# A change to a kernel

A Trainium2 kernel in Tile. Each change is traced through the code before it is run; then its result is given, and at the end why.

## The inputs

From the reference program:

~~~python
D_MODEL = 1024
BATCH = 1
SEQ = 512
DEPTH = 2
GRID_W = 64
N_MEM = 256
HEAD_DIM = 64
NA_HEADS = 6
NA_KH = 8
NA_KW = 16
DIL_PAIRS = ((128, 1), (512, 4), (2048, 16))
DIL_HEADS_PER_GROUP = 2
DIL_HEADS = 6
MEM_HEADS = 4
D_A = 384
D_B = 384
D_B_OUT = 128
D_M = 256
N_BRANCH = 3
D_IN = 3 * D_A + 3 * D_B + D_M + N_BRANCH * D_MODEL
D_FF = 2816
CONV_W = 3
Q_BLOCK = 128
RMS_EPS = 1e-6
NEG_INF = -1e30
kernel_name = 'hybrid_na_dilated_mem_encoder'
_drawn_inputs = setup_inputs
def setup_inputs(seed: int = 0) -> dict:
    key = jax.random.key(seed)
    ks = jax.random.split(key, 20)
    f32 = jnp.float32
    def nrm(k, shape, scale):
        return jax.random.normal(k, shape, f32) * scale
    def gain(k, shape):
        return 1.0 + 0.05 * jax.random.normal(k, shape, f32)
    return {
        'x': nrm(ks[0], (BATCH, SEQ, D_MODEL), 1.0),
        'mem': nrm(ks[1], (BATCH, N_MEM, D_MODEL), 1.0),
        'mem_norm_g': gain(ks[2], (D_MODEL,)),
        'g_pre_mix': gain(ks[3], (DEPTH, D_MODEL)),
        'w_in': nrm(ks[4], (DEPTH, D_MODEL, D_IN), D_MODEL ** -0.5),
        'rpb_na': nrm(ks[5], (DEPTH, NA_HEADS, 2 * NA_KH - 1, 2 * NA_KW - 1), 0.5),
        'w_mem_kv': nrm(ks[6], (DEPTH, D_MODEL, 2 * D_M), D_MODEL ** -0.5),
        'b_gate': nrm(ks[7], (DEPTH, N_BRANCH, D_MODEL), 0.1),
        'w_br_a': nrm(ks[8], (DEPTH, D_A, D_MODEL), D_A ** -0.5),
        'w_br_b': nrm(ks[9], (DEPTH, D_B_OUT, D_MODEL), D_B_OUT ** -0.5),
        'w_br_m': nrm(ks[10], (DEPTH, D_M, D_MODEL), D_M ** -0.5),
        'w_out': nrm(ks[11], (DEPTH, D_MODEL, D_MODEL), D_MODEL ** -0.5),
        'g_post_mix': gain(ks[12], (DEPTH, D_MODEL)),
        'g_pre_ffn': gain(ks[13], (DEPTH, D_MODEL)),
        'w_up': nrm(ks[14], (DEPTH, D_MODEL, 2 * D_FF), D_MODEL ** -0.5),
        'conv_w': nrm(ks[15], (DEPTH, CONV_W, 2 * D_FF), CONV_W ** -0.5),
        'conv_b': nrm(ks[16], (DEPTH, 2 * D_FF), 0.02),
        'w_down': nrm(ks[17], (DEPTH, D_FF, D_MODEL), D_FF ** -0.5),
        'g_post_ffn': gain(ks[18], (DEPTH, D_MODEL)),
    }
def setup_inputs(seed=0):
    import zlib
    import numpy as np
    out = dict(_drawn_inputs(seed))
    spreads = {}
    factors = {}
    for name, (base, spread) in spreads.items():
        noise = np.random.default_rng([zlib.crc32(name.encode()), seed]).standard_normal(out[name].shape)
        drawn = base * np.exp(spread * noise) if base else spread * noise
        out[name] = __import__('jax').numpy.asarray(drawn.astype(out[name].dtype))
    for name, factor in factors.items():
        out[name] = (out[name] * factor).astype(out[name].dtype)
    return out
~~~

## The kernel

This version passes the check below. Parts that the changes do not touch are left out, as marked.

~~~python
import heapq
import concourse.bass as bass
import concourse.tile as tile
from concourse import mybir
from concourse._compat import with_exitstack
F32 = mybir.dt.float32
F32R = mybir.dt.float32r
AF = mybir.ActivationFunctionType
ALU = mybir.AluOpType
AX = mybir.AxisListType
D_MODEL = 1024
SEQ = 512
GRID_W = 64
N_MEM = 256
# ... lines 15 to 17 left out
KD = D_MODEL // 128
NIN = 44
NFF = D_FF // 128
RMS_EPS = 1e-6
BIG = 1e30
HALVES = (slice(0, 256), slice(256, 512))
FULL = slice(0, 512)
FIRST = (0, 3, 6, 1, 4, 7)
# ... lines 26 to 36 stand in the diff
    def __init__(self, tc):
        self.tc, self.nc = tc, tc.nc
        self.clk, self.seq = 0.0, 0
        self.jobs, self.waiting, self.flags = [], [], set()
        self.prev, self.busy = None, False
    def pe(self, inst, cost):
        ins = inst.ins
        if self.prev is not None:
            self.tc.add_manual_dep(ins, self.prev.name, ORDER, reason="issue order")
        self.prev = ins
        self.clk += cost
    def spawn(self, gen, delay=0.0):
        self.seq += 1
        heapq.heappush(self.jobs, (self.clk + delay, self.seq, gen))
    def _step(self):
        due, _, gen = heapq.heappop(self.jobs)
        self.clk = max(self.clk, due)
# ... lines 54 to 63 left out
        if isinstance(got, str):
            if got in self.flags:
                self.spawn(gen)
            else:
                self.waiting.append((got, gen))
# ... lines 69 to 73 left out
    def give(self, flag):
        self.flags.add(flag)
        for f, gen in [w for w in self.waiting if w[0] == flag]:
            self.spawn(gen)
        self.waiting = [w for w in self.waiting if w[0] != flag]
    def need(self, *flags):
# ... lines 80 to 85 stand in the diff
    nc = tc.nc
# ... lines 87 to 93 stand in the diff
    ps_mm = ctx.enter_context(tc.tile_pool(name="ps_mm", bufs=3, space=bass.MemoryType.PSUM))
    ps_s = ctx.enter_context(tc.tile_pool(name="ps_s", bufs=2, space=bass.MemoryType.PSUM))
    ps_t = ctx.enter_context(tc.tile_pool(name="ps_t", bufs=2, space=bass.MemoryType.PSUM))
    ps_o = ctx.enter_context(tc.tile_pool(name="ps_o", bufs=1, space=bass.MemoryType.PSUM))
    uid, last_copy, last_act, crit, last_lo = [0], [None], [None], [None], {}
    wv = Woven(tc)
    def nm(s):
        uid[0] += 1
        return f"{s}_{uid[0]}"
    def big(dt=F32R, shape=(128, 512)):
        return mp.tile(list(shape), dt, tag="m", name=nm("m"))
# ... lines 105 to 111 stand in the diff
        return tp.tile(list(shape), F32, tag=tag, name=nm(tag), bufs=bufs)
    def smalls(n=2):
        return sp.tile([128, n], F32, tag="st", name=nm("st"))
    def mmbank(shape=(128, 512)):
        return ps_mm.tile(list(shape), F32, tag="mm", name=nm("mm"))
    def sbank(shape=(128, 512)):
        return ps_s.tile(list(shape), F32, tag="s", name=nm("s"))
    def tbank(shape=(128, 512)):
        return ps_t.tile(list(shape), F32, tag="pt", name=nm("pt"))
    def obank(p=64):
# ... lines 122 to 128 stand in the diff
        for k in range(0, KD, 2):
            nc.sync.dma_start(out=xs[k // 4][:, k % 4:k % 4 + 2, half], in_=xT[:, k:k + 2, half])
# ... lines 131 to 137 stand in the diff
    nc.gpsimd.memset(ones, 1.0)
    zero = const.tile([128, 8], F32, name="zero")
    nc.gpsimd.memset(zero, 0.0)
    ident = const.tile([128, 128], F32, name="ident")
    nc.gpsimd.dma_start(out=ident, in_=c_ident)
    vec = const.tile([128, depth, V_N], F32, name="vec")
# ... lines 144 to 146 left out
    mask = const.tile([128, 3, 256], F32, name="mask")
    tab0 = const.tile([128, 2, 515], F32, name="tab0")
    tab1 = const.tile([128, 2, 256], F32, name="tab1")
    def behind(ins, other):
# ... lines 151 to 157 stand in the diff
        nc.sync.dma_start(out=raw, in_=src)
        if slot is None:
            hi = wp.tile([128, K, C], F32R, tag="whi", name=nm("whi"), bufs=2)
            lo = wp.tile([128, K, C], F32R, tag="wlo", name=nm("wlo"), bufs=2)
            with tc.high_priority(offset=-WPRI):
                split(raw, hi, lo, eng)
            behind(last_copy[0], after)
            return [(hi[:, k, :], lo[:, k, :]) for k in range(K)]
        n = 512 // C
        w = []
        for k in range(0, K, n):
            c = min(n, K - k)
            hi, lo = slot(F32R, (128, c, C)), slot(F32R, (128, c, C))
            split(raw[:, k:k + c, :], hi, lo, eng)
            w += [(hi[:, i, :], lo[:, i, :]) for i in range(c)]
        return w
    def mm(ps, a, b, first, last, cost):
        wv.pe(nc.tensor.matmul(ps, a, b, start=first, stop=last), cost)
    def mm3(ps, a, b, first, last, n=512):
        (ah, al), (bh, bl) = a, b
        cost = max(n, 256) / 2400.0
        mm(ps, ah, bh, first, False, cost)
        mm(ps, ah, bl, False, False, cost)
        mm(ps, al, bh, False, last, cost)
    def transposes(ps, srcs):
        for i, s in enumerate(srcs):
            wv.pe(nc.tensor.transpose(ps[:, 128 * i:128 * i + 128], s, ident), 0.11)
    def linear(ps, w, rhs, cols=FULL, c0=0, k0=0, total=None):
        n = len(w)
        total = total or n
        for k in range(n):
# ... lines 189 to 219 stand in the diff
        transposes(ps, srcs)
        hi, lo = slot(), slot()
        split(ps, hi, lo)
# ... lines 223 to 233 stand in the diff
    def rstd_job(accs, n, box):
        nb = n // 128
        bank = tbank((128, n + nb))
        pr, pt = bank[:, 0:n], bank[:, n:n + nb]
        for i, a in enumerate(accs):
            for b in range(nb):
# ... lines 240 to 256 stand in the diff
        yield from rstd_job(acc if isinstance(acc, list) else [acc[:, half]], 256, box)
        for k in range(KD):
            normed(x[k][:, half], vec[:, l, goff + k:goff + k + 1], box[0], hs[k][0][:, half], hs[k][1][:, half],
                   G if k in LOG[l > 0 and goff == V_PRE] else V)
        crit[0] = last_copy[0]
# ... lines 262 to 276 stand in the diff
                nc.sync.dma_start(out=out[:, k, half], in_=x[k][:, half])
        if then is not None:
            yield 9.0
            yield from then(i)
    def h_tiles():
        return [(htile(), htile()) for _ in range(KD)]
    def mem_norm_job(l, hm, slot):
# ... lines 284 to 288 left out
        acc = small("h32", 4)
# ... lines 290 to 292 left out
        box = []
        yield from rstd_job([acc], N_MEM, box)
        for k in range(KD):
            t = slot(F32R, (128, 2, N_MEM))
            normed(raws[k], mg[:, k:k + 1], box[0], t[:, 0, :], t[:, 1, :])
            hm.append((t[:, 0, :], t[:, 1, :]))
        yield 1.2
        wv.give(f"mem{l}")
    def mem_v_job(l, vT, vm):
# ... lines 302 to 327 stand in the diff
    def group_banks():
        return [mmbank(), mmbank(), sbank(), sbank(), obank(128), tbank()]
    def run_group(grp, hs, half, flag, cols=None):
        if flag:
# ... lines 332 to 334 left out
        for i in range(0, len(ws), 2):
            for k in range(n):
                rhs = [t[:, half] for t in hs[k]]
                for w, ps in zip(ws[i:i + 2], pss[i:i + 2]):
                    mm3(ps[:, cols or half], w[k], rhs, k == 0, k == n - 1, 256)
                wv.tick()
    def proj(l, m, hs, after=None):
        w = weights(w_in[l, m], KD, 128, after=after)
# ... lines 343 to 381 stand in the diff
        return bass.AP(ap.tensor, ap.offset, [list(ap.ap[0]), [16, 2], [64, 8], [1, 16]])
    def a_bias(l, h):
        n01, n2r = ytile((128, 2, 256)), ytile((128, 2, 256))
        raw = n2r[:, 1, :]
        behind(nc.gpsimd.dma_start(out=raw, in_=rpb[l, h]).ins, last_lo.get(G))
        neg = (n01[:, 0, :], n01[:, 1, :], n01[:, 1, :], n2r[:, 0, :])
        for c, n in ((0, neg[0]), (1, neg[1]), (2, neg[3])):
            nc.gpsimd.tensor_sub(n, mask[:, c, :], raw)
        return neg
# ... lines 391 to 438 stand in the diff
        return ap.rearrange("p (j r) -> p r j", r=4)
    def r3(t):
        return t.rearrange("p (r j) -> p r j", r=4)
# ... lines 442 to 471 stand in the diff
        P, S1 = [], ytile((128, 2, 256))
        for c2 in range(2):
            r = 2 * cp + c2
# ... lines 475 to 528 stand in the diff
        q, (kt2, kl) = qm[pr][h % 2], km[pr]
        P = []
        for qp in range(2):
# ... lines 532 to 556 stand in the diff
        neg = a_bias(l, 0)
        for h in range(NA_HEADS):
            yield f"va{l}.{h // 2}"
            nxt = a_bias(l, h + 1) if h + 1 < NA_HEADS else None
            wv.spawn(a_head_job(l, h, qkva, neg, oa))
            neg = nxt
            yield STEP_A
        for g in range(3):
            yield f"vb{l}.{g}"
# ... lines 566 to 572 stand in the diff
            yield f"ob{l}.{sl}"
        yield f"qm{l}"
        for h in range(MEM_HEADS):
            wv.spawn(m_head_job(l, h, qm, km, vm, om))
            yield STEP_M
    def gated(l, br, m, hs, wbr, c0, ob, acc):
# ... lines 579 to 604 stand in the diff
        n0 = KD - n_half
        total = len(rhs)
        def one(m, ps, parts, cols, first):
            k0 = 0
            for w in parts:
                w = w()
                linear(ps, w, rhs, cols, 0, k0, total)
                k0 += len(w)
            post_norm_tile(l, goff, m, ps, og, acc, cols, first)
        for m in range(n0):
            one(m, mmbank(), w_of(m, None), FULL, m == 0)
        ws = {m: [p() for p in w_of(m, m - n0)] for m in range(n0, KD)}
        if mid is not None:
            mid()
        for i, half in enumerate(HALVES):
            order = list(range(n0, KD) if i == 0 else range(KD - 1, n0 - 1, -1))
            while order:
                n = 2 if n0 == 0 and i == 0 and len(order) == KD else 1
                pair, order = order[:n], order[n:]
                pss = [mmbank((128, 256)) for _ in pair]
                run_group(([sum(ws[m], []) for m in pair], pss), rhs, half, None, slice(0, 256))
                for m, ps in zip(pair, pss):
                    post_norm_tile(l, goff, m, ps, og, acc, half, n0 == 0 and len(order) + len(pair) == KD and m == pair[0])
            wv.spawn(end_job(l, goff, og, acc, acc2, i, None if then is None else (lambda i: then(acc2, i)), lat[i]))
# ... lines 629 to 639 stand in the diff
    gw = group_weights([w_in[0, m] for m in FIRST[:2]], (V, G))
    load_x(HALVES[1])
    wv.need(f"h0.{V_PRE}.0")
    with tc.issue_after(last_copy[0]):
        sqs = first_squares(HALVES[1])
# ... lines 645 to 650 left out
    km, vm = [], []
    for l in range(depth):
# ... lines 653 to 660 left out
        for pr in range(3):
# ... lines 662 to 674 left out
        acc = [None] * KD
# ... lines 676 to 686 left out
        for m in range(KD):
            if m % 2 == 0:
                wb = weights(w_brm[l, m // 2], 2, 256, big)
            gated(l, 2, m, hs, wb, 128 * (m % 2), om, acc)
            hi, lo = big(), big()
            split(acc[m], hi, lo)
# ... lines 693 to 699 stand in the diff
        for i in range(2):
            run_group((gw, pss), hs, HALVES[i], f"h{l}.{V_PREF}.{i}")
        fs, fence, n = [], crit[0], 0
        for j in range(NFF):
            ys = []
            for half in range(2):
                m = j + NFF * half
                if m in up:
                    ps = pss[up.index(m)]
                else:
                    n += 1
                    w = weights(w_up[l, m], KD, 128, after=fence if n <= 2 else None)
# ... lines 712 to 720 stand in the diff
            return [lambda p0=p0, pn=pn: weights(w_down[l, m, :, p0:p0 + pn, :], pn, 128,
                                                 htile if i is not None and (i == 1 or p0 == 16) else None)
                    for p0, pn in ((0, 8), (8, 8), (16, 6))]
        if l == depth - 1:
# ... lines 725 to 727 left out
        else:
            hm, km, vm = [], [], []
            wv.spawn(mem_norm_job(l + 1, hm, htile))
            box, pre = [], []
            def then(a, i, l=l, box=box):
                if i == 0:
                    box.extend(h_tiles())
# ... lines 735 to 745 stand in the diff
                    gw.extend(group_weights([w_in[l + 1, FIRST[m]]], [G if GEN[m] == 'G' else V]))
                wv.give(f"gw{l + 1}")
            sublayer_end(l, V_POSTF, w_of, fs, 1, then, (1.4, LAT1), lambda: wv.spawn(kv_ahead()))
            wv.need(f"kv{l + 1}")
# ... lines 750 to 754 left out
def _consts():
    import numpy as np
    f32 = np.float32
    ident = np.eye(128, dtype=f32)
# ... lines 759 to 770 left out
    tab0 = np.empty((128, 2, 515), f32)
    tab1 = np.empty((128, 2, 2, 128), f32)
# ... lines 773 to 780 left out
def _layout(inputs):
# ... lines 782 to 784 left out
    def tiles(w, c):
        d, n = w.shape[1:]
        return np.ascontiguousarray(w.reshape(L, d // 128, 128, n // c, c).transpose(0, 3, 2, 1, 4))
    def cols(v):
        return v.reshape(L, -1, 128)
# ... lines 790 to 793 left out
    vec = np.concatenate([cols(g["g_pre_mix"]), cols(g["g_post_mix"]), cols(g["g_pre_ffn"]), cols(g["g_post_ffn"]),
# ... lines 795 to 801 left out
    a["w_kv"] = tiles(g["w_mem_kv"], 128)
# ... lines 803 to 805 left out
    a["w_out"] = tiles(g["w_out"], 128)
# ... lines 807 to 812 left out
def kernel(**inputs):
# ... lines 814 to 820 left out
    arrays, args = {}, []
    for name in _INS:
        a = laid[name]
        arrays[f"in_{name}_dram"] = a
        args.append(nc.dram_tensor(f"in_{name}_dram", a.shape, _mybir.dt.from_np(a.dtype), kind="ExternalInput").ap())
# ... lines 826 to 831 left out
~~~

## The check

Each version is built for the chip and then run in the instruction-level simulator with its race detector on. The run must end, and the outputs must be finite and agree with the reference within bounds. A version can fail by a data race, a semaphore race, a deadlock, NaN or inf, wrong values, a read of memory that it has not written, or a refusal by the build. The simulator fills memory that was never written with NaN and refuses most reads of bytes that still belong to an earlier tile. Tile gives a tile its slot at its first write; tiles of one tag take their slots in the order in which the code first writes them, while other ready work may be reordered; a deadlock over slots is found when the kernel is built.

## Change 1, to the kernel above

~~~diff
--- before.py
+++ after.py
@@ -26,11 +26,13 @@
 ORDER = mybir.DependencyInfo(mybir.DependencyClass.NoSync, mybir.DependencyReason.DATA)
 V_PRE, V_POST, V_PREF, V_POSTF, V_BG, V_CW, V_CB = 0, 8, 16, 24, 32, 56, 188
 V_N = 232
-LAT_QK, LAT_SM, LAT_T, LAT_V, LAT_T2 = 1.0, 4.5, 1.5, 1.0, 0.6
-STEP_A, STEP_B, STEP_M = 9.0, 12.0, 8.0
+LAT_QK, LAT_SM, LAT_T, LAT_V, LAT_T2 = 1.0, 4.5, 1.5, 2.0, 0.6
+STEP_A, STEP_B, STEP_M = 9.0, 9.0, 5.5
 SQG, LOG, GEN, KVE, NH = {0: (), 1: ()}, {0: (), 1: ()}, 'GGVGVG', 'VVGG', 1
 SD1 = 4.0
 WPRI = 0
+MARGIN = 0.3
+MEM_ORDER = (0, 1, 2, 3)
 PRI = {}
 KVD, GWD, NG, LAT1 = 7.3, 1.0, 2, 12.0
 class Woven:
@@ -80,6 +82,19 @@
         for f in flags:
             while f not in self.flags:
                 self._step()
+class Counted:
+    def __init__(self, engine, wv, fixed, rate):
+        self.engine, self.wv, self.fixed, self.rate, self.t = engine, wv, fixed, rate, 0.0
+    def __getattr__(self, name):
+        op = getattr(self.engine, name)
+        def issue(*args, **kw):
+            out = kw["out"] if "out" in kw else args[0]
+            n = 1
+            for d in out.shape[1:]:
+                n *= d
+            self.t = max(self.t, self.wv.clk) + self.fixed + n * self.rate
+            return op(*args, **kw)
+        return issue
 @with_exitstack
 def tile_hybrid_encoder(ctx, tc, xT, memT, memg, vecs, rpb, w_in, w_kv, w_bra, w_brb, w_brm,
                         w_out, w_up, w_down, c_ident, c_mask, c_tab0, c_tab1, out):
@@ -87,7 +102,7 @@
     depth = w_in.shape[0]
     const = ctx.enter_context(tc.tile_pool(name="const", bufs=1))
     wp = ctx.enter_context(tc.tile_pool(name="wp", bufs=3))
-    mp = ctx.enter_context(tc.tile_pool(name="mp", bufs=38))
+    mp = ctx.enter_context(tc.tile_pool(name="mp", bufs=35))
     hp = ctx.enter_context(tc.tile_pool(name="hp", bufs=16))
     tp = ctx.enter_context(tc.tile_pool(name="tp", bufs=2))
     sp = ctx.enter_context(tc.tile_pool(name="sp", bufs=12))
@@ -105,7 +120,7 @@
     def htile(dt=F32R, shape=(128, 512)):
         return hp.tile(list(shape), dt, tag="h", name=nm("h"))
     def ktile(dt=F32R, shape=(128, 512)):
-        return tp.tile(list(shape), dt, tag="ka", name=nm("ka"), bufs=6)
+        return tp.tile(list(shape), dt, tag="ka", name=nm("ka"), bufs=9)
     def ytile(shape=(128, 512)):
         return tp.tile(list(shape), F32, tag="y", name=nm("y"), bufs=8)
     def small(tag, bufs, shape=(128, 256)):
@@ -122,7 +137,11 @@
         return ps_o.tile([p, 512], F32, tag="o", name=nm("o"))
     def f32(ap):
         return ap.bitcast(F32)
-    V, G = nc.vector, nc.gpsimd
+    G = nc.gpsimd
+    ACT, V = Counted(nc.scalar, wv, 0.1, 0.8e-3), Counted(nc.vector, wv, 0.065, 1.05e-3)
+    DUP, MDUP = G, G
+    def ready(least):
+        return max(least, max(ACT.t, V.t) - wv.clk + MARGIN)
     xs = [const.tile([128, 4, 512], F32, name=f"x{i}") for i in range(2)]
     x = [xs[k // 4][:, k % 4, :] for k in range(KD)]
     def load_x(half):
@@ -131,7 +150,7 @@
     load_x(HALVES[0])
     eps = const.tile([128, 1], F32, name="eps")
     nc.gpsimd.memset(eps, RMS_EPS)
-    nc.scalar.activation(smalls(1), eps, AF.Sqrt)
+    ACT.activation(smalls(1), eps, AF.Sqrt)
     mean = const.tile([128, 1], F32, name="mean")
     nc.gpsimd.memset(mean, 1.0 / D_MODEL)
     ones = const.tile([128, 128], F32, name="ones")
@@ -151,7 +170,7 @@
         if other is not None and ins is not other:
             tc.add_manual_dep(ins, other.name, ORDER, reason="issue order")
     def split(src, hi, lo, eng=None):
-        last_copy[0] = nc.scalar.copy(hi, src).ins
+        last_copy[0] = ACT.copy(hi, src).ins
         last_lo[eng or V] = (eng or V).tensor_sub(lo, src, f32(hi)).ins
     def weights(src, K, C, slot=None, eng=None, after=None):
         raw = wp.tile([128, K, C], F32, tag="wraw", name=nm("wraw"))
@@ -189,31 +208,34 @@
             mm3(ps, [t[:, c0:c0 + 128] for t in w[k]], [t[:, cols] for t in rhs[k0 + k]],
                 k0 + k == 0, k0 + k == total - 1, cols.stop - cols.start)
             wv.tick()
-    def mm_stacked(ps, row, q, k, kl, n):
+    def mm_stacked(ps, q, k, qh, kl, n):
         cost = n / 2400.0
         mm(ps, q, k, True, False, cost)
-        mm(ps, q[row:row + 64, :], kl[row:row + 64, :], False, True, cost)
-    def stack_split(src, view, tiles, scale):
+        mm(ps, qh, kl, False, True, cost)
+    def part(hi, lo, src, scale):
+        if scale is None:
+            split(src, hi, lo)
+        else:
+            ACT.activation(hi, src, AF.Copy, scale=scale)
+            V.scalar_tensor_tensor(out=lo, in0=src, scalar=scale, in1=f32(hi), op0=ALU.mult, op1=ALU.subtract)
+    def stack_split(ps, tiles, scale=None, pv=lambda t: t, tv=lambda t: t):
         for t, row in zip(tiles, (0, 64)):
-            s, a, b = src[row:row + 64], view(t)[row:row + 64], view(t)[64 - row:128 - row]
-            nc.scalar.activation(a, s, AF.Copy, scale=scale)
-            nc.vector.scalar_tensor_tensor(out=b, in0=s, scalar=scale, in1=f32(a), op0=ALU.mult, op1=ALU.subtract)
-    def twice_split(src, tiles, lo, scale, eng=None):
+            part(tv(t[row:row + 64]), tv(t[64 - row:128 - row]), pv(ps[row:row + 64]), scale)
+    def twice_split(ps, tiles, lo, scale=None, eng=None):
         for t, row in zip(tiles, (0, 64)):
-            s, a = src[row:row + 64], t[row:row + 64]
-            nc.scalar.activation(a, s, AF.Copy, scale=scale)
+            a = t[row:row + 64]
+            part(a, lo[row:row + 64], ps[row:row + 64], scale)
             if eng is None:
-                nc.scalar.activation(t[64 - row:128 - row], s, AF.Copy, scale=scale)
+                ACT.activation(t[64 - row:128 - row], ps[row:row + 64], AF.Copy, scale=scale or 1.0)
             else:
                 eng.tensor_copy(t[64 - row:128 - row], a)
-            nc.vector.scalar_tensor_tensor(out=lo[row:row + 64], in0=s, scalar=scale, in1=f32(a), op0=ALU.mult, op1=ALU.subtract)
     def mm1(ps, a, b, first, last, n):
         mm(ps, a, b, first, last, 4 * n / 2400.0)
     def transpose_copy(srcs):
         ps = tbank()
         transposes(ps, srcs)
         t = big(F32)
-        nc.scalar.copy(t, ps)
+        ACT.copy(t, ps)
         return t
     def transpose_split(srcs, slot=big):
         ps = tbank()
@@ -223,11 +245,11 @@
         return hi, lo
     def sumsq_add(acc, src, first, slot=None, eng=None):
         if first:
-            nc.scalar.activation(acc, src, AF.Square)
+            ACT.activation(acc, src, AF.Square)
         else:
             n = acc.shape[-1]
             sq = slot((128, 256)) if slot else small("sq2", 4) if n == 256 else small("sq", 1, (128, 512))
-            nc.scalar.activation(sq, src, AF.Square)
+            ACT.activation(sq, src, AF.Square)
             (eng or V).tensor_add(acc, acc, sq)
     def acctile():
         return small("acc", 2, (128, 512))
@@ -240,17 +262,17 @@
                 mm(pt[:, b:b + 1], a[:, 128 * b:128 * b + 128], mean, i == 0 and b == 0,
                    i == len(accs) - 1 and b == nb - 1, 0.11)
         rs = smalls(nb)
-        crit[0] = nc.scalar.activation(rs, pt, AF.Sqrt, bias=eps, scale=1.0).ins
-        nc.vector.reciprocal(rs, rs)
+        crit[0] = ACT.activation(rs, pt, AF.Sqrt, bias=eps, scale=1.0).ins
+        V.reciprocal(rs, rs)
         diag = small("h32", 4, (128, n))
         for b in range(nb):
-            nc.vector.tensor_scalar_mul(diag[:, 128 * b:128 * b + 128], ident, rs[:, b:b + 1])
+            V.tensor_scalar_mul(diag[:, 128 * b:128 * b + 128], ident, rs[:, b:b + 1])
         yield 1.2
         mm(pr, ones, diag, True, True, n * 4 / 2400.0)
         box.append(pr)
     def normed(src, g, rs, hi, lo, eng=None):
         h32 = small("h32", 4)
-        nc.vector.scalar_tensor_tensor(out=h32, in0=src, scalar=g, in1=rs, op0=ALU.mult, op1=ALU.mult)
+        V.scalar_tensor_tensor(out=h32, in0=src, scalar=g, in1=rs, op0=ALU.mult, op1=ALU.mult)
         split(h32, hi, lo, eng)
     def pre_norm_job(l, goff, acc, hs, i):
         half, box = HALVES[i], []
@@ -262,15 +284,15 @@
         yield 1.2
         wv.give(f"h{l}.{goff}.{i}")
     def post_norm_tile(l, goff, m, ps, og, acc, cols, first):
-        nc.scalar.activation(og[m][:, cols], ps, AF.Copy, scale=vec[:, l, goff + m:goff + m + 1])
+        ACT.activation(og[m][:, cols], ps, AF.Copy, scale=vec[:, l, goff + m:goff + m + 1])
         sumsq_add(acc[:, cols], ps, first)
     def end_job(l, goff, og, acc, acc2, i, then, lat):
         half, box = HALVES[i], []
         yield lat
         yield from rstd_job([acc[:, half]], 256, box)
         for k in range(KD):
-            nc.vector.tensor_mul(og[k][:, half], og[k][:, half], box[0])
-            nc.vector.tensor_add(x[k][:, half], x[k][:, half], og[k][:, half])
+            V.tensor_mul(og[k][:, half], og[k][:, half], box[0])
+            V.tensor_add(x[k][:, half], x[k][:, half], og[k][:, half])
             if acc2 is not None:
                 sumsq_add(acc2[:, half], x[k][:, half], k == 0, None, G if k in SQG[goff == V_POSTF] else V)
             else:
@@ -302,26 +324,24 @@
         yield 1.2
         pt = sbank((128, 2, 128))
         transposes(pt.rearrange("p a b -> p (a b)"), [vT[:, 128 * j:128 * j + 128] for j in range(2)])
-        t = big(F32R, (128, 2, 2, 128))
-        split(pt, t[:, 0], t[:, 1])
+        t = big(F32R, (128, 2, 2, 2, 64))
+        split(pt.rearrange("p a (b d) -> p a b d", b=2), t[:, :, :, 0, :], t[:, :, :, 1, :])
         vm.append(t)
         wv.give(f"vm{l}.{len(vm)}")
     def mem_kv(l, hm, km, vm, pre=()):
         wv.need(f"mem{l}")
-        for m in range(4):
-            w = pre[m] if m < len(pre) else weights(w_kv[l, m], KD, 128, big if m == 3 and l else None,
-                                                    G if l and KVE[m] == 'G' else V)
+        kl = big(F32R, (128, 2, N_MEM))
+        for i, m in enumerate(MEM_ORDER):
+            w = pre[i] if pre else weights(w_kv[l, m], KD, 128)
             ps = mmbank((128, N_MEM))
             linear(ps, w, hm, slice(0, N_MEM))
             if m < 2:
-                if m == 0:
-                    kl = big(F32R, (128, 2, N_MEM))
                 t = big(F32R, (128, 2, N_MEM))
-                twice_split(ps, (t[:, 0, :], t[:, 1, :]), kl[:, m, :], 1.0)
+                twice_split(ps, (t[:, 0, :], t[:, 1, :]), kl[:, m, :], None, MDUP)
                 km.append((t, kl[:, m, :]))
             else:
                 vT = big(F32, (128, 256))
-                nc.scalar.copy(vT, ps)
+                ACT.copy(vT, ps)
                 wv.spawn(mem_v_job(l, vT, vm))
     def group_weights(srcs, engs):
         return [weights(s, KD, 128, big, e) for s, e in zip(srcs, engs)]
@@ -343,39 +363,55 @@
         ps = mmbank()
         linear(ps, w, hs)
         return ps
-    def v_job(vT, vs, flag, transpose=transpose_split):
-        yield LAT_V
+    def v_split(srcs):
+        ps = tbank((128, 2, 2, 2, 64))
+        transposes(ps.rearrange("p a b c d -> p (a b c d)"), srcs)
+        out = []
+        for a in range(2):
+            t = big(F32R, (128, 2, 2, 2, 64))
+            split(ps[:, a], t[:, :, :, 0, :], t[:, :, :, 1, :])
+            out += [[t[:, b, c] for c in range(2)] for b in range(2)]
+        return out
+    def mm_values(po, v, p, cols, first, last, n, view=lambda t: t):
+        cost = n / 2400.0
+        for i in ((1, 0) if last else (0, 1)):
+            if i == 0:
+                mm(cols(po), v.rearrange("p a b -> p (a b)"), view(p[0]), first, last, cost)
+            else:
+                mm(cols(po[0:64]), v[:, 0, :], view(p[1]), False, False, cost)
+    def out_split(po, hi, lo, view=lambda t: t):
+        split(view(po[0:64]), hi, lo)
+        V.tensor_add(lo, view(po[64:128]), f32(lo))
+    def v_job(vT, vs, flag, transpose=v_split):
+        yield ready(LAT_V)
         vs.append(transpose([vT[:, 128 * j:128 * j + 128] for j in range(4)]))
         yield 1.5
         wv.give(flag)
     def softmax_rows(P, S, negmax):
         den = smalls(1)
-        nc.scalar.activation(P, S, AF.Exp, bias=negmax, scale=-1.0, accum_out=den)
-        nc.vector.reciprocal(den, den)
-        nc.vector.tensor_scalar_mul(P, P, den)
+        ACT.activation(P, S, AF.Exp, bias=negmax, scale=-1.0, accum_out=den)
+        V.reciprocal(den, den)
+        V.tensor_scalar_mul(P, P, den)
     def a_block(ap):
         return ap.rearrange("p (i b c) -> p b i c", i=8, b=4)
     def a_q(ps, qkv):
-        hi, lo = big(), big()
-        v4 = lambda t: t.rearrange("p (b i c) -> p b i c", b=4, i=8)
-        split(a_block(ps), v4(hi), v4(lo))
-        qkv[0].append((hi, lo))
+        tiles = (big(), big())
+        stack_split(ps, tiles, None, a_block, lambda t: t.rearrange("p (b i c) -> p b i c", b=4, i=8))
+        qkv[0].append(tiles)
     def a_k(ps, qkv):
-        kk = [ktile(F32R, (128, 528)) for _ in range(2)]
+        kk = [ktile(F32R, (128, 528)) for _ in range(3)]
         for t in kk:
             nc.gpsimd.tensor_copy(t[:, 0:8], zero)
             nc.gpsimd.tensor_copy(t[:, 520:528], zero)
-        nc.scalar.activation(kk[0][:, 8:520], ps, AF.Copy, scale=-0.125)
-        nc.vector.scalar_tensor_tensor(out=kk[1][:, 8:520], in0=ps, scalar=-0.125, in1=f32(kk[0][:, 8:520]),
-                                       op0=ALU.mult, op1=ALU.subtract)
+        twice_split(ps, [t[:, 8:520] for t in kk[:2]], kk[2][:, 8:520], -0.125, DUP)
         qkv[1].append(kk)
     def a_v(ps, qkv, flag):
         vT = small("sq", 1, (128, 512))
         ps3 = ps.rearrange("p (r c) -> p r c", r=8)
         vv = vT.rearrange("p (j r c) -> p j r c", j=4, r=8)
-        nc.scalar.copy(vv[:, 1:4], ps3[:, :, 8:56].rearrange("p r (j c) -> p j r c", j=3))
-        nc.vector.tensor_copy(vv[:, 0, :, 8:16], ps3[:, :, 0:8])
-        nc.vector.tensor_copy(vv[:, 0, :, 0:8], ps3[:, :, 56:64])
+        ACT.copy(vv[:, 1:4], ps3[:, :, 8:56].rearrange("p r (j c) -> p j r c", j=3))
+        V.tensor_copy(vv[:, 0, :, 8:16], ps3[:, :, 0:8])
+        V.tensor_copy(vv[:, 0, :, 0:8], ps3[:, :, 56:64])
         wv.spawn(v_job(vT, qkv[2], flag))
     def kwin(t, b):
         ap = t[:, 16 * b:16 * b + 480]
@@ -391,48 +427,40 @@
     def a_head_job(l, h, qkv, neg, oa):
         qs, ks, vs = qkv
         pr, row = h // 2, 64 * (h % 2)
-        qh, ql = (t[row:row + 64, :] for t in qs[pr])
-        kh, kl = (t[row:row + 64, :] for t in ks[pr])
+        q, k, kl = qs[pr][h % 2], ks[pr][h % 2], ks[pr][2][row:row + 64, :]
         P = []
         for bp in range(2):
             s = sbank((128, 2, 256))
             for b2 in range(2):
                 b = 2 * bp + b2
                 qsl = slice(128 * b, 128 * b + 128)
-                mm3(s[:, b2, :], (qh[:, qsl], ql[:, qsl]), (kwin(kh, b), kwin(kl, b)), True, True, 256)
+                mm_stacked(s[:, b2, :], q[:, qsl], kwin(k, b), q[row:row + 64, qsl], kwin(kl, b), 256)
             S = ytile((128, 2, 256))
             for b2 in range(2):
                 b = 2 * bp + b2
                 m = smalls(1)
-                nc.vector.tensor_tensor_reduce(out=S[:, b2, :], in0=s[:, b2, :], in1=neg[b],
+                V.tensor_tensor_reduce(out=S[:, b2, :], in0=s[:, b2, :], in1=neg[b],
                                                op0=ALU.add, op1=ALU.min, accum_out=m, scale=1.0, scalar=3e38)
                 softmax_rows(S[:, b2, :], S[:, b2, :], m)
                 P.append(S[:, b2, :])
-            yield LAT_QK if bp == 0 else LAT_SM
-        vh, vl = vs[pr]
+            yield LAT_QK if bp == 0 else ready(LAT_SM)
         c0, c1 = slice(0, 128), slice(128, 256)
         t0 = transpose_split([P[0][:, c0], P[3][:, c1], P[0][:, c1], P[1][:, c0]])
-        yield LAT_T2
+        yield ready(LAT_T2)
         t1 = transpose_split([P[1][:, c1], P[2][:, c0], P[2][:, c1], P[3][:, c0]])
-        yield LAT_T
-        po = obank()
-        po2 = po.rearrange("p (b q) -> p b q", b=4)
-        order = ((0, t0, 0, po2[:, 0:4:3, :]), (1, t0, 256, po[:, 0:256]),
-                 (2, t1, 0, po[:, 128:384]), (3, t1, 256, po[:, 256:512]))
-        order = (order[0], order[2], order[1], order[3])
-        for j, t, off, dst in order:
-            vsl = slice(128 * j + row, 128 * j + row + 64)
-            rhs = [u[:, off:off + 256] for u in t]
-            if j == 0:
-                rhs = [u.rearrange("p (b q) -> p b q", b=2) for u in rhs]
-            mm3(dst, (vh[:, vsl], vl[:, vsl]), rhs, j == 0, j == 3, 256)
+        yield ready(LAT_T)
+        po = obank(128)
+        four = lambda t: t.rearrange("p (b q) -> p b q", b=4)
+        order = ((0, t0, 0, lambda t: four(t)[:, 0:4:3, :]), (2, t1, 0, lambda t: t[:, 128:384]),
+                 (1, t0, 256, lambda t: t[:, 0:256]), (3, t1, 256, lambda t: t[:, 256:512]))
+        for i, (j, t, off, cols) in enumerate(order):
+            mm_values(po, vs[pr][j][h % 2], [u[:, off:off + 256] for u in t], cols, i == 0, i == 3, 256,
+                      (lambda u: u.rearrange("p (b q) -> p b q", b=2)) if j == 0 else (lambda u: u))
         if h % 2 == 0:
             oa.append((big(), big()))
         dh, dl = oa[pr]
-        src = po2.rearrange("p b (i c) -> p b i c", i=8)
-        a, b_ = a_block(dh[row:row + 64, :]), a_block(dl[row:row + 64, :])
-        nc.scalar.copy(a, src)
-        nc.vector.tensor_sub(b_, src, f32(a))
+        out_split(po, a_block(dh[row:row + 64, :]), a_block(dl[row:row + 64, :]),
+                  lambda t: four(t).rearrange("p b (i c) -> p b i c", i=8))
         yield 1.5
         wv.give(f"oa{l}.{h}")
     def b_cls(ap):
@@ -442,30 +470,28 @@
     def b_q(g, ps, qkv):
         if g > 0:
             t = big(F32)
-            nc.scalar.activation(r3(t), b_cls(ps), AF.Copy, scale=-0.125)
+            ACT.activation(r3(t), b_cls(ps), AF.Copy, scale=-0.125)
             qkv[0].append(t)
             return
-        hi, lo = big(), big()
-        nc.scalar.activation(r3(hi), b_cls(ps), AF.Copy, scale=-0.125)
-        nc.vector.scalar_tensor_tensor(out=r3(lo), in0=b_cls(ps), scalar=-0.125, in1=f32(r3(hi)),
-                                       op0=ALU.mult, op1=ALU.subtract)
-        qkv[0].append((hi, lo))
+        tiles = (big(), big())
+        stack_split(ps, tiles, -0.125, b_cls, r3)
+        qkv[0].append(tiles)
     def b_k(g, ps, qkv):
         if g > 0:
             t = big(F32)
-            nc.scalar.copy(r3(t), b_cls(ps))
+            ACT.copy(r3(t), b_cls(ps))
             qkv[1].append(t)
             return
-        hi, lo = big(), big()
-        split(ps, hi, lo)
-        qkv[1].append((hi, lo))
+        kk = [big() for _ in range(3)]
+        twice_split(ps, kk[:2], kk[2], None, DUP)
+        qkv[1].append(kk)
     def b_v(g, ps, qkv, flag):
         vT = small("sq", 1, (128, 512))
         if g == 0:
-            nc.scalar.copy(vT, ps)
+            ACT.copy(vT, ps)
         else:
-            nc.scalar.copy(r3(vT), b_cls(ps))
-        wv.spawn(v_job(vT, qkv[2], flag, transpose_copy if g else transpose_split))
+            ACT.copy(r3(vT), b_cls(ps))
+        wv.spawn(v_job(vT, qkv[2], flag, transpose_copy if g else v_split))
     def b_job(l, sl, cp, qkv, po, ob):
         qs, ks, vs = qkv
         row = 64 * sl
@@ -475,54 +501,51 @@
             rsl = slice(128 * r, 128 * r + 128)
             S = ytile()
             s0 = sbank()
-            mm3(s0, [t[row:row + 64, rsl] for t in qs[0]], [t[row:row + 64, :] for t in ks[0]], True, True)
+            mm_stacked(s0, qs[0][sl][:, rsl], ks[0][sl], qs[0][sl][row:row + 64, rsl], ks[0][2][row:row + 64, :], 512)
             m0, m1 = smalls(1), smalls(1)
-            nc.vector.tensor_tensor_reduce(out=S, in0=s0, in1=tab0[:, sl, 3 - r:515 - r],
+            V.tensor_tensor_reduce(out=S, in0=s0, in1=tab0[:, sl, 3 - r:515 - r],
                                            op0=ALU.add, op1=ALU.min, accum_out=m0, scale=1.0, scalar=3e38)
             s1 = sbank((128, 2, 128))
             for g in (1, 2):
                 mm1(s1[:, g - 1, :], qs[g][row:row + 64, rsl], ks[g][row:row + 64, rsl], True, True, 128)
-            nc.vector.tensor_tensor_reduce(out=S1[:, c2, :], in0=s1.rearrange("p a b -> p (a b)"), in1=tab1[:, sl, :],
+            V.tensor_tensor_reduce(out=S1[:, c2, :], in0=s1.rearrange("p a b -> p (a b)"), in1=tab1[:, sl, :],
                                            op0=ALU.add, op1=ALU.min, accum_out=m1, scale=1.0, scalar=3e38)
-            nc.vector.tensor_tensor(out=m0, in0=m0, in1=m1, op=ALU.min)
+            V.tensor_tensor(out=m0, in0=m0, in1=m1, op=ALU.min)
             d0, d1 = smalls(1), smalls(1)
-            nc.scalar.activation(S, S, AF.Exp, bias=m0, scale=-1.0, accum_out=d0)
-            nc.scalar.activation(S1[:, c2, :], S1[:, c2, :], AF.Exp, bias=m0, scale=-1.0, accum_out=d1)
-            nc.vector.tensor_add(d0, d0, d1)
-            nc.vector.reciprocal(d0, d0)
-            nc.vector.tensor_scalar_mul(S, S, d0)
-            nc.vector.tensor_scalar_mul(S1[:, c2, :], S1[:, c2, :], d0)
+            ACT.activation(S, S, AF.Exp, bias=m0, scale=-1.0, accum_out=d0)
+            ACT.activation(S1[:, c2, :], S1[:, c2, :], AF.Exp, bias=m0, scale=-1.0, accum_out=d1)
+            V.tensor_add(d0, d0, d1)
+            V.reciprocal(d0, d0)
+            V.tensor_scalar_mul(S, S, d0)
+            V.tensor_scalar_mul(S1[:, c2, :], S1[:, c2, :], d0)
             P.append([S[:, 128 * i:128 * i + 128] for i in range(4)]
                      + [S1[:, c2, 128 * i:128 * i + 128] for i in range(2)])
-            yield LAT_QK if c2 == 0 else LAT_SM
+            yield LAT_QK if c2 == 0 else ready(LAT_SM)
         tt = []
         for i in range(3):
             tt.append((transpose_copy if i == 2 else transpose_split)(
                 [P[c2][2 * i + a] for a in range(2) for c2 in range(2)]))
-            yield LAT_T2 if i < 2 else LAT_T
+            yield ready(LAT_T2) if i < 2 else ready(LAT_T)
         for kt in range(4):
-            vsl = slice(128 * kt + row, 128 * kt + row + 64)
             off = 256 * (kt % 2)
-            mm3(po[:, 256 * cp:256 * cp + 256], [t[:, vsl] for t in vs[0]], [t[:, off:off + 256] for t in tt[kt // 2]],
-                kt == 0 and cp == 0, False, 256)
-        for g in (1, 2):
-            for c2 in range(2):
-                r = 2 * cp + c2
-                vsl = slice(128 * r + row, 128 * r + row + 64)
-                off = 256 * (g - 1) + 128 * c2
-                mm1(po[:, 128 * r:128 * r + 128], vs[g][:, vsl], tt[2][:, off:off + 128],
-                    False, cp == 1 and g == 2 and c2 == 1, 128)
+            mm_values(po, vs[0][kt][sl], [t[:, off:off + 256] for t in tt[kt // 2]],
+                      lambda t: t[:, 256 * cp:256 * cp + 256], kt == 0 and cp == 0, kt == 3 and cp == 1, 256)
+            if kt != 2:
+                continue
+            for g in (1, 2):
+                for c2 in range(2):
+                    r = 2 * cp + c2
+                    vsl = slice(128 * r + row, 128 * r + row + 64)
+                    off = 256 * (g - 1) + 128 * c2
+                    mm1(po[0:64, 128 * r:128 * r + 128], vs[g][:, vsl], tt[2][:, off:off + 128], False, False, 128)
         if cp == 1:
             dh, dl = ob
-            src = r3(po)
-            a, b_ = b_cls(dh[row:row + 64, :]), b_cls(dl[row:row + 64, :])
-            nc.scalar.copy(a, src)
-            nc.vector.tensor_sub(b_, src, f32(a))
+            out_split(po, b_cls(dh[row:row + 64, :]), b_cls(dl[row:row + 64, :]), r3)
             yield 1.5
             wv.give(f"ob{l}.{sl}")
     def m_q(ps, qm):
         tiles = (ktile(), ktile())
-        stack_split(ps, lambda t: t, tiles, -0.125)
+        stack_split(ps, tiles, -0.125)
         qm.append(tiles)
     def m_head_job(l, h, qm, km, vm, om):
         pr, row = h // 2, 64 * (h % 2)
@@ -532,25 +555,25 @@
             s = sbank((128, 2, 256))
             for q2 in range(2):
                 qsl = slice(128 * (2 * qp + q2), 128 * (2 * qp + q2) + 128)
-                mm_stacked(s[:, q2, :], row, q[:, qsl], kt2[:, h % 2, :], kl, 256)
+                mm_stacked(s[:, q2, :], q[:, qsl], kt2[:, h % 2, :], q[row:row + 64, qsl], kl[row:row + 64, :], 256)
             m = smalls(2)
-            nc.vector.tensor_reduce(out=m, in_=s, op=ALU.min, axis=AX.X)
+            V.tensor_reduce(out=m, in_=s, op=ALU.min, axis=AX.X)
             S = ytile((128, 2, 256))
             for q2 in range(2):
                 softmax_rows(S[:, q2, :], s[:, q2, :], m[:, q2:q2 + 1])
                 P.append(S[:, q2, :])
-            yield LAT_QK if qp == 0 else LAT_SM
+            yield LAT_QK if qp == 0 else ready(LAT_SM)
         tt = []
         for kt in range(2):
             tt.append(transpose_split([P[q][:, 128 * kt:128 * kt + 128] for q in range(4)]))
-            yield LAT_T2 if kt == 0 else LAT_T
-        po = obank()
+            yield ready(LAT_T2) if kt == 0 else ready(LAT_T)
+        po = obank(128)
         for kt in range(2):
-            mm3(po, (vm[pr][:, 0, kt, row:row + 64], vm[pr][:, 1, kt, row:row + 64]), tt[kt], kt == 0, kt == 1)
+            mm_values(po, vm[pr][:, kt, h % 2], tt[kt], lambda t: t, kt == 0, kt == 1, 512)
         if h % 2 == 0:
             om.append((big(), big()))
         dh, dl = om[pr]
-        split(po, dh[row:row + 64, :], dl[row:row + 64, :])
+        out_split(po, dh[row:row + 64, :], dl[row:row + 64, :])
         yield 1.5
         wv.give(f"om{l}.{h}")
     def attention_job(l, qkva, qkvb, qm, km, vm, oa, ob, om):
@@ -566,7 +589,7 @@
         yield f"oa{l}.5"
         ob.append((ktile(), ktile()))
         for sl in range(2):
-            po = obank()
+            po = obank(128)
             for cp in range(2):
                 wv.spawn(b_job(l, sl, cp, qkvb, po, ob[0]))
                 yield STEP_B
@@ -579,26 +602,26 @@
         psg = proj(l, 20 + 8 * br + m, hs)
         gs = ytile()
         c = V_BG + 8 * br + m
-        last_act[0] = nc.scalar.activation(gs, psg, AF.Sigmoid, bias=vec[:, l, c:c + 1], scale=1.0).ins
+        last_act[0] = ACT.activation(gs, psg, AF.Sigmoid, bias=vec[:, l, c:c + 1], scale=1.0).ins
         psb = mmbank()
         linear(psb, wbr, ob, FULL, c0)
         if br == 0:
-            nc.vector.tensor_mul(acc[m], psb, gs)
+            V.tensor_mul(acc[m], psb, gs)
         else:
-            nc.vector.tensor_mul(gs, psb, gs)
+            V.tensor_mul(gs, psb, gs)
             (V if br == 2 and m >= 6 else G).tensor_add(acc[m], acc[m], gs)
     def conv(l, m, ps):
         y = ytile()
         col = lambda o: vec[:, l, o + m:o + m + 1]
-        nc.scalar.activation(y, ps, AF.Identity, bias=col(V_CB), scale=col(V_CW + 44))
-        nc.vector.scalar_tensor_tensor(out=y[:, 1:512], in0=ps[:, 0:511], scalar=col(V_CW), in1=y[:, 1:512],
+        ACT.activation(y, ps, AF.Identity, bias=col(V_CB), scale=col(V_CW + 44))
+        V.scalar_tensor_tensor(out=y[:, 1:512], in0=ps[:, 0:511], scalar=col(V_CW), in1=y[:, 1:512],
                                        op0=ALU.mult, op1=ALU.add)
-        nc.vector.scalar_tensor_tensor(out=y[:, 0:511], in0=ps[:, 1:512], scalar=col(V_CW + 88), in1=y[:, 0:511],
+        V.scalar_tensor_tensor(out=y[:, 0:511], in0=ps[:, 1:512], scalar=col(V_CW + 88), in1=y[:, 0:511],
                                        op0=ALU.mult, op1=ALU.add)
         return y
     def sublayer_end(l, goff, w_of, rhs, n_half, then, lat=(1.4, 1.8), mid=None):
         with tc.issue_after(last_act[0]):
-            nc.scalar.activation(smalls(1), eps, AF.Sqrt)
+            ACT.activation(smalls(1), eps, AF.Sqrt)
         og = [ytile() for _ in range(KD)]
         acc = acctile()
         acc2 = acctile() if then is not None else None
@@ -629,11 +652,11 @@
     def first_squares(half):
         sqs = [ytile((128, 256)) for _ in range(KD)]
         for k in range(KD):
-            nc.scalar.activation(sqs[k], x[k][:, half], AF.Square)
+            ACT.activation(sqs[k], x[k][:, half], AF.Square)
             if k % 2:
-                nc.vector.tensor_add(sqs[k], sqs[k], sqs[k - 1])
+                V.tensor_add(sqs[k], sqs[k], sqs[k - 1])
             if k in (3, 5):
-                nc.vector.tensor_add(sqs[k], sqs[k], sqs[k - 2])
+                V.tensor_add(sqs[k], sqs[k], sqs[k - 2])
         return sqs[5::2]
     hs = h_tiles()
     wv.spawn(pre_norm_job(0, V_PRE, first_squares(HALVES[0]), hs, 0))
@@ -693,7 +716,7 @@
             ms.append((hi, lo))
         up = (0, 22, 1, 23, 2, 24)
         hs = h_tiles()
-        sublayer_end(l, V_POST, lambda m, i: [lambda: weights(w_out[l, m], KD, 128, (None, None, ktile, big)[min(i, 3)])],
+        sublayer_end(l, V_POST, lambda m, i: [lambda: weights(w_out[l, m], KD, 128, (None, None, ktile, ktile, big)[min(i, 4)])],
                      ms, 8, lambda a, i, l=l, hs=hs: pre_norm_job(l, V_PREF, a, hs, i))
         gw = group_weights([w_up[l, m] for m in up], (G,) * 6)
         pss = group_banks()
@@ -712,9 +735,9 @@
                     ps = mmbank()
                     linear(ps, w, hs)
                 ys.append(conv(l, m, ps))
-            last_act[0] = nc.scalar.activation(ys[0], ys[0], AF.Gelu_apprx_tanh).ins
-            nc.vector.tensor_mul(ys[0], ys[0], ys[1])
-            hi, lo = (big(), big()) if j < 19 else (ktile(), ktile())
+            last_act[0] = ACT.activation(ys[0], ys[0], AF.Gelu_apprx_tanh).ins
+            V.tensor_mul(ys[0], ys[0], ys[1])
+            hi, lo = (big if j < 18 else ktile)(), (big if j < 17 else ktile)()
             split(ys[0], hi, lo)
             fs.append((hi, lo))
         def w_of(m, i):
@@ -735,11 +758,11 @@
                 return pre_norm_job(l + 1, V_PRE, a, box, i)
             gw = []
             def kv_ahead(l=l, pre=pre, gw=gw):
-                pre.append(weights(w_kv[l + 1, 0], KD, 128, htile))
+                pre.append(weights(w_kv[l + 1, MEM_ORDER[0]], KD, 128, htile))
                 yield KVD
-                for m in (1, 2, 3):
+                for i in (1, 2, 3):
                     yield 0.9
-                    pre.append(weights(w_kv[l + 1, m], KD, 128, big, G if KVE[m] == 'G' else V))
+                    pre.append(weights(w_kv[l + 1, MEM_ORDER[i]], KD, 128, big, G if KVE[i] == 'G' else V))
                 wv.give(f"kv{l + 1}")
                 for m in range(NG):
                     yield GWD
~~~

### Trace

1. Hunks, in order:
   - Constants: LAT_V 2.0, STEP_B 9.0, STEP_M 5.5, MARGIN, MEM_ORDER.
   - New class `Counted`.
   - Tag "m" goes 38→35, tag "ka" 6→9.
   - `ACT`, `V` become wrappers; `DUP, MDUP = G, G`; `ready`.
   - `mm_stacked`, `stack_split`, `twice_split` are rewritten; `part` is new.
   - The mem V tile gets shape (128,2,2,2,64); `kl` is taken before the loop; `pre[i]`.
   - `v_split`, `mm_values`, `out_split` are new; `a_q`, `a_k`, `b_q`, `b_k` change layouts.
   - The A, B and M jobs use stacked scores and a 128-row `obank`.
   - `w_out` slots: ktile for i = 2, 3. FFN: big up to j<18 (hi) and j<17 (lo).

2. `Counted`: does the wrapper break a use of the engine? `__getattr__` fires only for names not set in `__init__`, so `self.t` and `self.wv` resolve directly. `issue` returns the instruction, so `.ins` survives. `out` is keyword or first argument in every printed call. `eng or V` sees a plain object, which is truthy, and `last_lo[eng or V]` hashes by identity. `max(self.t, wv.clk)` makes `t` monotone. `ready` yields a float, as the latencies did.

3. SBUF bytes per partition.
   - const: 16384+512+512+32+64+1856+3072+4128+2048+32, about 28640.
   - wp: 3·4096 + 4·4096 = 28672.
   - mp: 35·2048 = 71680. hp: 32768.
   - ka: 9·2112 = 19008. y: 16384. acc 4096, sq2 4096, h32 4096, sq 2048. st about 384.
   - The sum is 211872 against about 208 KiB. Growth is 6336−6144 = 192. Unprinted tiles cannot be counted, but the earlier version held them too. It fits on the printed figures, with about 1 KB left.

4. Q/K halves. For A, `stack_split` writes tile 0 as rows 0-63 hi, rows 64-127 lo (both from `ps[0:64]`), and tile 1 as rows 64-127 hi, rows 0-63 lo. `twice_split` writes hi in both halves of K tile h%2 and lo in `lo[row:row+64]`. Score: K=128 gives (qh+ql)·kh; then `q[row:row+64]`, which is hi for both heads, times `kl[row:row+64]`. Those are the three terms of the old `mm3`. Scale −0.125 is on K for A, on Q for B, on Q for M, each once. All three `kk` tiles get columns 0:8 and 520:528 zeroed, and 8:520 written in both halves, so `kwin` reads nothing unwritten.

5. Is the duplicate legal on GpSimd? `eng.tensor_copy(t[64-row:128-row], a)` reads and writes SBUF; PSUM is read only by ACT and V in `part`. The Trainium skill's PSUM page forbids GpSimd there, and no operand breaks that. Starts are 0 and 64. Tile orders the copy after ACT's write of `a`.

6. V layout. `ps` is (128,a,b,c,d) with source j = 2a+b at column 128j, head c, depth d. `split(ps[:, a], t[:,:,:,0,:], t[:,:,:,1,:])` fills both planes, and `vs[pr][j][h%2]` is [hi 64 | lo 64]. Two tiles per call, as before. M: `vm[pr][:, kt, h % 2]` indexes key block then head, matching `p a (b d)`.

7. Output accumulation for A. Does one start cover the bank? The first matmul is `i == 0`, 128 rows, columns of blocks 0 and 3, start True. The skill's PSUM page says first_mm clears the bank's bits over the quadrants written, here all four. Trip j=2 writes blocks 1, 2 with start False on clear bits, so it overwrites; its second matmul adds into `po[0:64]`. j=1 adds into blocks 0, 1. The last, j=3, runs (1, 0): the 64-row matmul first, then the 128-row one with stop on blocks 2, 3. Every block is written on both halves. Rows 64-127 hold vl·ph only, and `out_split` adds them to `lo` after `lo = po − hi`. That `tensor_add` has one PSUM input and one SBUF input, so neither the two-PSUM rule nor the two-SBUF-quadrant hazard applies.

8. B: can cp=1 reach `po` before cp=0's start? cp=1 is spawned 9.0 later and runs identical stages. Each due time is clk plus a constant or max(clk+least, T+margin), monotone in clk, and ties go by sequence, so cp=0 stays ahead at every stage. The `mm1` adds sit inside kt==2, after kt=0 wrote both column ranges they use; the final matmul is cp=1, kt=3, with stop on 128 rows. The next `obank` is taken only after `ob{l}.{sl}`.

9. Slots of "ka". A uses 3·3 = 9. m_q needs 4 more, served by pair 0 and one tile of pair 1, which finish with heads 0-3; formerly 4 of 6 were needed in the same way. ob needs 2 after `oa{l}.5`. `w_out` at i=2 and i=3: 4 each, 8 ≤ 9. FFN: hi j=18..21 is 4, lo j=17..21 is 5, together 9.

10. Slots of "m". FFN: 18+17 = 35, exactly the pool. `w_out`: ms 16 plus 4·4 = 32. Attention: A 12, B 4+5+4 = 13, mem 3+2, 30 in all; oa pair 0 makes 32 with transient vT below 35, and heads 0, 1 free 4 before pair 1 writes. After `oa{l}.5`: oa 6 + B 13 + mem 5 = 24. The gating accumulators' allocation stands in left-out lines; if they are 8 "m" tiles with 4 for weights, acc[6] sits at 24+4+7 = 35, still within. B tiles also fall away as gating proceeds. No cycle follows from printed lines.

11. "y" and "sq". B holds 3 per job, 6 over two, within 8. If `ready` lengthens an A head, the next S waits on transposes of an earlier head; those need no later S, so the chain advances. vT with bufs=1 waits for transposes of its predecessor, spawned at 2.0 or later; those depend on the older vT, on a tbank, of which one remains beside the group's, and, through `wv.pe`, on the PE instructions before them.

12. `mem_kv`: `pre` has four entries when non-empty, since `kv{l+1}` is needed first; the order is 0..3 on both sides. `kl` takes its slot at first write, unchanged.

13. Forecast: no fault follows. The remaining risk is the tight "m" pool around unprinted lines. The riskiest new access is the 64-row accumulation beside the 128-row one in `po`; `first` with `i == 0` on all 128 rows, ahead of all others, closes it.

Verdict before the run: it passes the check (chance of passing: 80 in 100).

### Result

The version passed the check.

## Why change 1 passed

A near version deadlocked:

~~~text
DeadlockException: Deadlock detected!
Tile m_826_3708 (needed by I-3710, InstTensorTensor from kernel.py::95) is waiting for a slot of tag 'm' of pool 'mp' (bufs=35); all of that tag's slots are held by m_697_3267, m_698_3268, m_705_3313, m_706_3314, m_716_3365, m_717_3366, m_724_3411, m_725_3412, m_735_3463, m_736_3464, m_743_3509, m_744_3510, m_754_3561, m_755_3562, m_762_3607, m_763_3608, m_803_3663, m_804_3664, m_805_3667, m_806_3668, m_808_3673, m_809_3674, m_810_3677, m_811_3678, m_813_3683, m_814_3684, m_815_3687, m_816_3688, m_818_3693, m_819_3694, m_820_3697, m_821_3698, m_823_3703, m_824_3704, m_825_3707.
[cut]
~~~

From that version to this one (the hunks that bear on the fault; 11 others are left out):

~~~diff
--- before.py
+++ after.py
@@ -709,5 +717,5 @@
         up = (0, 22, 1, 23, 2, 24)
         hs = h_tiles()
-        sublayer_end(l, V_POST, lambda m, i: [lambda: weights(w_out[l, m], KD, 128, (None, None, ktile, big)[min(i, 3)])],
+        sublayer_end(l, V_POST, lambda m, i: [lambda: weights(w_out[l, m], KD, 128, (None, None, ktile, ktile, big)[min(i, 4)])],
                      ms, 8, lambda a, i, l=l, hs=hs: pre_norm_job(l, V_PREF, a, hs, i))
         gw = group_weights([w_up[l, m] for m in up], (G,) * 6)
@@ -730,5 +738,5 @@
             last_act[0] = ACT.activation(ys[0], ys[0], AF.Gelu_apprx_tanh).ins
             V.tensor_mul(ys[0], ys[0], ys[1])
-            hi, lo = (big(), big()) if j < 19 else (ktile(), ktile())
+            hi, lo = (big if j < 18 else ktile)(), (big if j < 17 else ktile)()
             split(ys[0], hi, lo)
             fs.append((hi, lo))
~~~

The place where the near version stopped is tag "m" in `sublayer_end` for `w_out`. There `n_half` is 8, so the code prepares all eight weights before it issues any of their matmuls. `weights` cuts K=8, C=128 into two pieces with a hi and a lo tile each, which is 4 "m" tiles per weight taken through `big`. `ms` holds 16 more until the last of those matmuls.

This version has `(None, None, ktile, ktile, big)[min(i, 4)]`: i = 4 to 7 use `big`, and 16 + 16 = 32 fits in 35. The two `ktile` weights take 8 of the 9 "ka" slots.

The near version had `(None, None, ktile, big)[min(i, 3)]`: i = 3 to 7, five weights, 16 + 20 = 36. Its message shows that state: 16 holders from m_697 to m_763, 19 from m_803 to m_825, and m_826, the last lo tile, waiting in an InstTensorTensor (likely the `tensor_sub` in `split`). No holder can be freed: each is still read by the second half's matmuls, which the chained issue order puts after weight 7's matmuls of the first half, and those read m_826.

The FFN line changed too: `j < 19` would keep 38 tiles, the new line 18 + 17 = 35. The near version's message does not reach that place (not run).

The kernel before the change had both old lines, and `bufs=38` protected them. The rule, slots taken at first write, is stated under "The check", and the message fits it.

On a chip. No chip run of this version is shown, and a pass in the simulator leaves that open.

The trace in hindsight. Step 10 decided it, with "ms 16 plus 4·4 = 32" and "18+17 = 35"; step 9's "ka" counts of 8 and 9 also recount.

Step 10 leaves tiles out of "oa pair 0 makes 32 with transient vT below 35". `transpose_split(srcs, slot=big)` runs twice per A head and takes 4 more "m" tiles, so with all 30 live the sum would be 36. The two q tiles of pair 0 are last read by scores that come before head 1's transposes, so at that point it is at most 28 + 2 + 4 = 34, before any mem vT. Its 24 after `oa{l}.5` omits 5 tiles per `b_job`; two jobs make 34. The pass settles that no cycle forms there, not the exact peak.

Step 10's gating count of 35 rests on left-out lines and a guess, so it does not show a fit. Step 3's unprinted tiles rest on left-out lines too. The remaining counts and layouts hold on recounting.

To carry over. When a change shrinks a pool tag, recount every place that fills that tag before any holder is released, with tiles per weight times weights plus the held operands, and include transient tiles taken through default slots.
